# A change to a kernel

A Trainium2 kernel in raw Bass. Each change is traced through the code before it is run; then its result is given, and at the end why.

## The inputs

From the reference program:

~~~python
D_MODEL = 1024
BATCH = 1
SEQ = 512
DEPTH = 2
N_A = DEPTH // 2
N_B = DEPTH - N_A
N_DENSE = (DEPTH + 1) // 2
N_MOE = DEPTH // 2
POOL_WINDOWS = (2, 4, 8, 16)
N_POOL_GROUPS = len(POOL_WINDOWS)
GW = D_MODEL // N_POOL_GROUPS
HEAD_DIM = 64
N_HEADS = D_MODEL // HEAD_DIM
Q_BLOCK = 128
D_FF = 2816
N_EXPERTS = 8
TOP_K = 2
D_FF_EXPERT = 3584
EXPERT_BLOCK = 128
RMS_EPS = 1e-6
kernel_name = "yoco_pool_stickbreak_moe_trunk"
_drawn_inputs = setup_inputs
def setup_inputs(seed: int = 0) -> dict:
    key = jax.random.key(seed)
    ks = jax.random.split(key, 16)
    f32 = jnp.float32
    def nrm(k, shape, fan_in):
        return jax.random.normal(k, shape, f32) * (fan_in ** -0.5)
    def gain(k, shape):
        return 1.0 + 0.02 * jax.random.normal(k, shape, f32)
    return {
        "x": jax.random.normal(ks[0], (BATCH, SEQ, D_MODEL), f32),
        "g_mix": gain(ks[1], (DEPTH, D_MODEL)),
        "g_ffn": gain(ks[2], (DEPTH, D_MODEL)),
        "pool_w": nrm(ks[3], (N_A, N_POOL_GROUPS, GW, GW), GW),
        "pool_scale": gain(ks[4], (N_A, D_MODEL)),
        "g_kv": gain(ks[5], (D_MODEL,)),
        "w_kv": nrm(ks[6], (D_MODEL, 2 * D_MODEL), D_MODEL),
        "w_q": nrm(ks[7], (N_B, D_MODEL, D_MODEL), D_MODEL),
        "w_o": nrm(ks[8], (N_B, D_MODEL, D_MODEL), D_MODEL),
        "ffn_in": nrm(ks[9], (N_DENSE, D_MODEL, 2 * D_FF), D_MODEL),
        "ffn_out": nrm(ks[10], (N_DENSE, D_FF, D_MODEL), D_FF),
        "w_router": nrm(ks[11], (N_MOE, D_MODEL, N_EXPERTS), D_MODEL),
        "moe_in": nrm(ks[12], (N_MOE, N_EXPERTS, D_MODEL, 2 * D_FF_EXPERT), D_MODEL),
        "moe_out": nrm(ks[13], (N_MOE, N_EXPERTS, D_FF_EXPERT, D_MODEL), D_FF_EXPERT),
        "g_final": gain(ks[14], (D_MODEL,)),
    }
def setup_inputs(seed=0):
    import zlib
    import numpy as np
    out = dict(_drawn_inputs(seed))
    spreads = {}
    factors = {'g_kv': 3.289, 'g_final': 2.86}
    for name, (base, spread) in spreads.items():
        noise = np.random.default_rng([zlib.crc32(name.encode()), seed]).standard_normal(out[name].shape)
        drawn = base * np.exp(spread * noise) if base else spread * noise
        out[name] = __import__('jax').numpy.asarray(drawn.astype(out[name].dtype))
    for name, factor in factors.items():
        out[name] = (out[name] * factor).astype(out[name].dtype)
    return out
~~~

## The kernel

This version passes the check below. Parts that the changes do not touch are left out, as marked.

~~~python
from contextlib import ExitStack
import concourse.bass as bass
from concourse import mybir
F32 = mybir.dt.float32
F32R = mybir.dt.float32r
I32 = mybir.dt.int32
U32 = mybir.dt.uint32
ALU = mybir.AluOpType
ACT = mybir.ActivationFunctionType
AX_X = mybir.AxisListType.X
P = 128
def trunk(nc, x, g_mix, g_ffn, pool_w, pool_scale, g_kv, w_kv, w_q, w_o, ffn_in, ffn_out,
          w_router, moe_in, moe_out, g_final, out):
    _, T, D = x.shape
    DT, TT = D // P, T // P
    NG, GW = pool_w.shape[1], pool_w.shape[2]
    WINDOWS = (2, 4, 8, 16)
    FF = ffn_out.shape[1]
    NE, FE = moe_out.shape[1], moe_out.shape[2]
    HD = 64
    NH = D // HD
    EPS = 1e-6
    RING = 4
    SUB = 2048
    CW = SUB // DT
    AHEAD = 3
    F_TILES = FF // P
    F_HALF = (12, F_TILES - 12)
    S_POOL = 0
    S_FFN = 1
    S_IN = (S_FFN, S_FFN + F_HALF[0] + 8)
    S_OUT = (S_FFN + F_HALF[0], S_FFN + F_TILES + 8)
    S_K = S_FFN + F_TILES + 16
    S_V = S_K + 4
    S_Q = S_V + 4
    S_O = S_Q + 4
    S_MOE = S_O + 4
    NT = 144
    MAX_EXTRA = (2 * T - 1) // NT
    MAX_TASKS = NE + MAX_EXTRA
    FE_TILES = FE // P
    SUBS_IN = FE_TILES
    Q_OUT = D // 256
    SUBS_OUT = Q_OUT * 4
    FS = FE_TILES // 4
    SUBS_TASK = SUBS_IN + SUBS_OUT
    assert SUBS_TASK % RING == 0 and SUBS_IN % RING == 0
    with ExitStack() as ctx:
        base = 16512
        place = [base]
        def at(name, shape, dt, offset):
            return nc.alloc_sbuf_tensor_at(name, shape, dt, offset=offset)
        def take(nbytes):
            o = place[0]
            place[0] += nbytes
            return o
# ... lines 57 to 59 left out
        o_big = take(12 * T * 4 * 2)
        o_tmp = take(5 * T * 4)
        o_const = place[0]
# ... lines 63 to 72 left out
        PAD = WINDOWS[-1]
# ... lines 74 to 76 left out
        KT = at("KT", [P, DT, T], F32, o_big)
        QT = at("QT", [P, DT, T], F32, o_big + 16384)
        V = at("V", [P, TT, D], F32, o_big + 32768)
        SEG = {0: 0, 1: 512, 3: 896, 2: 1024}
        HC = 1280
        E = at("E", [P, 2, HC], F32, o_tmp)
# ... lines 83 to 86 left out
        def const(name, shape, dt=F32):
            n = 4
            for s in shape[1:]:
                n *= s
            return at(name, shape, dt, take((n + 31) // 32 * 32))
        NV = 6 * DT
        gains_in = at("gains_in", [NV, P], F32, o_tmp)
        gains = const("gains", [P, NV])
# ... lines 95 to 105 left out
        SLOTS = 2 * P
        o_pick = o_big
        pick = at("pick", [P, TT, SLOTS], F32, o_pick)
# ... lines 109 to 111 left out
        x_sel = at("x_sel", [P, 2, DT, NT], F32R, o_xT)
        hid = at("hid", [P, 2, FE_TILES, NT], F32R, o_xT + 2 * DT * NT * 4)
        o_yT = o_xT + 2 * (DT + FE_TILES) * NT * 4
        yT = at("yT", [P, 2, 2, SLOTS], F32, o_yT)
        assert o_yT + 4 * SLOTS * 4 <= o_big
        gate_s = at("gate_s", [P, 2, 2, NT], F32, o_tmp)
        up_s = at("up_s", [P, 2, 2, NT], F32, o_tmp + 4 * NT * 4)
        y_s = at("y_s", [P, 2, 2, NT], F32, o_tmp + 8 * NT * 4)
        TC = MAX_TASKS + 1
        o_t = [o_tmp]
        def table(name, shape, dt=F32):
            n = 4
            for k in shape[1:]:
                n *= k
            a = at(name, shape, dt, o_t[0])
            o_t[0] += (n + 31) // 32 * 32
            return a
        logits, top_v = table("logits", [P, TT, NE]), table("top_v", [P, TT, NE])
        top_i, top_f = table("top_i", [P, TT, NE], U32), table("top_f", [P, TT, NE])
        first, second = table("first", [P, TT, NE]), table("second", [P, TT, NE])
        chosen, gate_e = table("chosen", [P, TT, NE]), table("gate_e", [P, TT, NE])
        rank, row_e = table("rank", [P, TT, NE]), table("row_e", [P, TT, NE])
        gates = table("gates", [P, 4, TT])
        cnt = table("cnt", [P, NE])
        extra = table("extra", [P, 3, NE])
        cum = table("cum", [P, 4, NE + 4])
        before = table("before", [P, NE])
        n_f = table("n_f", [P, 1])
        is_mine = table("is_mine", [P, TC, NE])
        is_past = table("is_past", [P, 2, TC - NE, NE])
        start = table("start", [P, TC, NE])
        e_f = table("e_f", [P, TC])
        wide = table("wide", [P, TT, TC, NE])
        assert o_t[0] <= o_const
        pos = const("pos", [P, TT, TC])
        row_gate = const("row_gate", [P, TT, TC, 2])
        task_e = const("task_e", [P, TC], I32)
        n_tasks_i = const("n_tasks_i", [P, 1], I32)
        slot_iota = const("slot_iota", [P, NT])
        e_iota = const("e_iota", [P, NE])
        row0 = const("row0", [P, TT])
        spare_row = const("spare_row", [P, 2])
# ... lines 154 to 157 left out
        info = const("info", [P, 2, 2])
        info_t = const("info_t", [P, 2])
        info_row = const("info_row", [P, 2], I32)
        ss = const("ss", [P, TT])
        primed = const("primed", [P, 7])
        wait_holder = const("wait_holder", [P, 1])
        y2_dram = nc.dram_tensor("y2_dram", (2 * T + SLOTS, D), F32, kind="Internal").ap()
        y2_in = at("y2_in", [P, TT, 2, D], F32, o_xT)
        sq_out = at("sq_out", [P, 2, D], F32, o_xT + TT * 2 * D * 4)
        psum = ctx.enter_context(nc.psum_tensor("psum", [P, 8, T], F32))
        assert place[0] <= nc.sbuf_usable_end, place[0]
        def sem(name):
            return ctx.enter_context(nc.semaphore(name))
# ... lines 171 to 184 left out
        hp_step = sem("hp_step")
# ... lines 186 to 197 left out
        gap_ready, gap_exp, chosen_ready, ranks_done, tables_ready = (
            sem("gap_ready"), sem("gap_exp"), sem("chosen_ready"), sem("ranks_done"), sem("tables_ready"))
        cleared = sem("cleared")
        pick_ready, sel_done, sel_hi, sel_lo, info_done, info_ready = (
            sem("pick_ready"), sem("sel_done"), sem("sel_hi"), sem("sel_lo"), sem("info_done"),
            sem("info_ready"))
        g_half, g_summed, g_silu, u_half, u_summed, m_ready, mh_hi, mh_lo = (
            sem("g_half"), sem("g_summed"), sem("g_silu"), sem("u_half"), sem("u_summed"),
            sem("m_ready"), sem("mh_hi"), sem("mh_lo"))
        y_half, yT_ready, y_turned, y_kept, rows_stored = (
            sem("y_half"), sem("yT_ready"), sem("y_turned"), sem("y_kept"), sem("rows_stored"))
        y2_landed, sum_step, ss_ready, root_end, out_ready = (
            [sem(f"y2_landed{k}") for k in range(TT)], sem("sum_step"), sem("ss_ready"), sem("root_end"), sem("out_ready"))
        G_MIX, G_FFN, G_SCALE, G_KV = 0, 16, 32, 40
        def load(sp, c, dst, src, I=0):
            if not (isinstance(I, int) and c + 4 * I < RING):
                sp.wait_ge(lo_ready, c + 4 * I - RING + 1)
            sp.dma_start(dst, src).then_inc(raw_landed[c % RING], 16)
        def split_hi(act, c, I=0):
            act.wait_ge(raw_landed[c % RING], 16 * (c // RING + I + 1))
            if not (isinstance(I, int) and c + 4 * I < RING):
                act.wait_ge(w_used, c + 4 * I - RING + 1)
            act.activation(w_hi[:, c % RING, :], raw[:, c % RING, :], ACT.Copy).then_inc(hi_ready, 1)
        def split_lo(dve, c, I=0):
            dve.wait_ge(hi_ready, c + 4 * I + 1)
            dve.tensor_tensor(w_lo[:, c % RING, :], raw[:, c % RING, :],
                              w_hi[:, c % RING, :].bitcast(F32), ALU.subtract).then_inc(lo_ready, 1)
        def product(pe, o, whi, wlo, hi, lo, start, stop):
            pe.matmul(o, whi, hi, start=start, stop=False)
            pe.matmul(o, whi, lo, start=False, stop=False)
            return pe.matmul(o, wlo, hi, start=False, stop=stop)
        def w_tile(c, k, f, n=CW):
            s = slice(k * n + f * P, k * n + f * P + P)
            return w_hi[:, c % RING, s], w_lo[:, c % RING, s]
        def in_columns(w, c0, n=CW):
            return w.rearrange("(k p) n -> p k n", p=P)[:, :, c0:c0 + n]
        def sub3(c, k, n):
            return raw[:, c % RING, 0:k * n].rearrange("p (k n) -> p k n", k=k)
        def column_done(eng, c, f, I=0):
            eng.wait_ge(w_used if f else half_done, c + 4 * I + 1)
        def column_done_q(eng, m, I):
            eng.wait_ge(w_used if m % 2 else half_done, S_Q + m // 2 + I + 1)
        PAIRS = FE_TILES // 2
        C2 = S_MOE + SUBS_IN
        def task_loop(eng, body):
            eng.wait_ge(tables_ready, 1)
            n_tasks = eng.value_load(n_tasks_i[0:1, 0:1], min_val=NE, max_val=MAX_TASKS)
            with eng.Fori(0, MAX_TASKS) as t:
                with eng.If(t < n_tasks):
                    body(t)
            return n_tasks
        def head_z(h):
            return psum[:, 3 * (h % 2):3 * (h % 2) + 3, :].rearrange("p b t -> p (b t)")[:, 0:HC]
        block = ctx.enter_context(nc.Block())
        @block.sync
        def _(sp):
            for t in range(TT):
                sp.dma_start(x_in[:, t, :], x[0, t * P:(t + 1) * P, :]).then_inc(x_landed[t], 16)
            c = S_POOL
            load(sp, c, sub3(c, DT, GW), in_columns(pool_w[0].rearrange("g c n -> (g c) n"), 0))
# ... lines 258 to 275 left out
            def task_loads(t, e):
                w1 = moe_in[0][bass.ds(e, 1)].rearrange("a (k p) n -> p (a k) n", p=P)
                w2 = moe_out[0][bass.ds(e, 1)].rearrange("a (f p) n -> p (a f) n", p=P)
                T11 = t * (SUBS_TASK // RING)
                with sp.Fori(0, PAIRS // 2) as i:
                    for j in range(4):
                        c = S_MOE + j
                        load(sp, c, sub3(c, DT, CW),
                             w1[:, :, bass.ds(4 * P * i + ((j % 2) * FE + (j // 2) * CW), CW)], T11 + i)
                with sp.Fori(0, Q_OUT) as q:
                    for j in range(4):
                        load(sp, C2 + j, sub3(C2 + j, FS, CW),
                             w2[:, j * FS:(j + 1) * FS, bass.ds(CW * q, CW)], T11 + q)
            with sp.Fori(0, NE) as t:
                task_loads(t, t)
            sp.wait_ge(tables_ready, 1)
            n_tasks = sp.value_load(n_tasks_i[0:1, 0:1], min_val=NE, max_val=MAX_TASKS)
            with sp.Fori(NE, MAX_TASKS) as t:
                with sp.If(t < n_tasks):
                    task_loads(t, sp.value_load(task_e[0:1, bass.ds(t, 1)], min_val=0, max_val=NE - 1))
            for j in range(AHEAD):
                load(sp, S_MOE + j, raw[:, (S_MOE + j) % RING, 0:8], ffn_in[0, 0:P, 0:8], n_tasks * (SUBS_TASK // RING))
            sp.wait_ge(rows_stored, 32 * n_tasks + 32)
            sp.wait_ge(sel_lo, DT * n_tasks + DT)
            for k in range(TT):
                sp.dma_start(y2_in[:, k, :, :], y2_dram[2 * k * P:2 * (k + 1) * P, :]
                             .rearrange("(p two) d -> p two d", two=2)).then_inc(y2_landed[k], 16)
            for k in range(TT):
                sp.wait_ge(out_ready, k + 1)
                sp.dma_start(out[0, k * P:(k + 1) * P, :], x2_rows[:, k, :]).then_inc(stored, 16)
            sp.wait_ge(stored, 16 * TT)
        @block.gpsimd
        def _(pool):
# ... lines 309 to 342 left out
            pool.iota(e_iota[:, :], pattern=[[1, NE]], base=0, channel_multiplier=0, **f).then_inc(cleared, 1)
            pool.iota(row0[:, :], pattern=[[2 * P, TT]], base=1, channel_multiplier=2, **f).then_inc(cleared, 1)
            pool.iota(spare_row[:, :], pattern=[[P, 2]], base=2 * T + 1, channel_multiplier=1,
                      **f).then_inc(cleared, 1)
# ... lines 347 to 349 left out
            pool.wait_ge(o_added, DT)
            pool.memset(pick[:, :, NT:], 0.0).then_inc(cleared, 1)
            pool.memset(yT[:, :, :, NT:], 0.0).then_inc(cleared, 1)
            for h in range(2):
                c = slice(h * (D // 2), (h + 1) * (D // 2))
                pool.dma_start(g_row[:, c], g_final[c].partition_broadcast(P)).then_inc(rows_stored, 16)
            def task(t):
                with pool.Fori(0, PAIRS // 2) as i:
                    for p in range(2):
                        n = PAIRS * t + 2 * i + p
                        place_ = bass.ds(4 * i + 2 * p, 2)
                        pool.wait_ge(m_ready, n + 3)
                        pool.tensor_copy(hid[:, 0, place_, :], up_s[:, p, :, :]).then_inc(mh_hi, 1)
                        pool.wait_ge(mh_hi, n + 1)
                        pool.tensor_tensor(hid[:, 1, place_, :], up_s[:, p, :, :],
                                           hid[:, 0, place_, :].bitcast(F32), ALU.subtract).then_inc(mh_lo, 1)
                pool.wait_ge(y_kept, 4 * t + 6)
                pool.tensor_tensor(wait_holder[:, :], eps[:, :], eps[:, :], ALU.add)
                for b, n in enumerate((P, NT - P)):
                    pool.indirect_dma_start(
                        out=y2_dram[:, :],
                        out_offset=bass.IndirectOffsetOnAxis(ap=info_row[0:n, b:b + 1].bitcast(U32), axis=0),
                        in_=y_rows[0:n, b, :], in_offset=None).then_inc(rows_stored, 16)
            for k in range(2):
                pool.memset(ss[:, k:k + 1], 0.0).then_inc(mh_lo, 1)
# ... lines 375 to 383 left out
            def square(n, d):
                if d >= 2:
                    act.wait_ge(acc_step, 6 * (n - 1) + max(1, d - 2))
                elif n > 1:
                    act.wait_ge(sq_summed, n - 1)
                act.activation(tmp[:, d % 2, :], xT[:, d, :], ACT.Square).then_inc(sq_ready, 1)
            def root(n):
                act.wait_ge(sq_summed, n)
                act.activation(tmp[:, 2, :], psum[:, 0, :], ACT.Sqrt, bias=eps[:, :],
                               scale=1.0 / D).then_inc(root_ready, 1)
            def h_round(n):
                for d in range(DT):
                    act.wait_ge(hf_ready, DT * (n - 1) + d + 1)
                    act.activation(hT_hi[:, d, :], tmp[:, 3 + d % 2, :], ACT.Copy).then_inc(h_hi, 1)
# ... lines 398 to 419 left out
            def hidden(c, F, I):
                column_done(act, c, F % 2, I)
                if F >= 2 or not isinstance(I, int):
                    act.wait_ge(hm_ready, F + 4 * I - 1)
                act.activation(tmp[:, F % 2, :], psum[:, F % 2, :], ACT.Silu).then_inc(sil_ready, 1)
            def hidden_round(F, I, place_):
                act.wait_ge(hm_ready, F + 4 * I + 1)
                act.activation(place_, tmp[:, 3 + F % 2, :], ACT.Copy).then_inc(hid_hi_ready, 1)
# ... lines 428 to 438 left out
                def pair(p, I):
                    c = S_IN[half] + 2 * p + AHEAD
                    split_hi(act, c, I)
                    for f in range(2):
                        hidden(c - AHEAD, f0 + 2 * p + f, I)
                    split_hi(act, c + 1, I)
                    for f in range(2):
                        hidden_round(f0 + 2 * p + f, I, hid_hi[:, bass.ds(2 * p + f + 4 * I, 1), :]
                                     .rearrange("p a t -> p (a t)"))
# ... lines 448 to 480 left out
            def keep_q(m, I=0):
                column_done_q(act, m, I)
                act.activation(QT[:, bass.ds(m + 2 * I, 1), :].rearrange("p a t -> p (a t)"), psum[:, 7 if m else 6, :],
                               ACT.Copy, scale=HD ** -0.5).then_inc(proj_kept, 1)
# ... lines 485 to 487 left out
            def softplus_part(h, I):
                n, first_uses = h + 4 * I, isinstance(I, int) and h < 2
                act.wait_ge(z_done, n + 1)
                if not first_uses:
                    act.wait_ge(av_done, n - 1)
                e = E[:, h % 2, :]
                act.activation(e, head_z(h), ACT.Abs).then_inc(abs_ready, 1)
                act.wait_ge(abs_ready, n + 1)
                act.activation(e, e, ACT.Exp, scale=-1.0).then_inc(exp_ready, 1)
                act.wait_ge(exp_ready, n + 1)
                act.activation(e, e, ACT.Ln, bias=1.0).then_inc(ln_ready, 1)
            def weights(h, I):
                act.wait_ge(c_done, h + 4 * I + 1)
                act.activation(E[:, h % 2, :], head_z(h), ACT.Exp).then_inc(a_ready, 1)
            def o_round(p, I):
                act.wait_ge(av_done, 2 * p + 4 * I + 2)
                act.activation(oT_hi[:, bass.ds(p + 2 * I, 1), :].rearrange("p a t -> p (a t)"), psum[:, 6, :],
                               ACT.Copy).then_inc(o_hi_ready, 1)
# ... lines 506 to 537 left out
            def keep_x2(d):
                act.wait_ge(x2_turned, d + 1)
                act.activation(x2_rows[:, :, d * P:(d + 1) * P], psum[:, 6 + d % 2, :].rearrange("p (t f) -> p t f", t=TT),
                               ACT.Copy).then_inc(x2_kept, 1)
# ... lines 542 to 556 left out
            def select(t):
                for k in range(DT):
                    act.wait_ge(sel_done, DT * t + k + 1)
                    act.activation(x_sel[:, 0, k, :], psum[:, k % 4, 0:NT], ACT.Copy,
                                   scale=gains[:, G_FFN + DT + k:G_FFN + DT + k + 1]).then_inc(sel_hi, 1)
            select(0)
            def task(t):
                T11 = t * (SUBS_TASK // RING)
                with act.Fori(0, PAIRS // 2) as i:
                    for p in range(2):
                        n = PAIRS * t + 2 * i + p
                        c = S_MOE + 2 * p
                        split_hi(act, c + AHEAD, T11 + i)
                        column_done(act, c, 1, T11 + i)
                        act.wait_ge(m_ready, n + 1)
                        act.activation(gate_s[:, p, :, :], psum[:, 0:2, NT:2 * NT], ACT.Copy).then_inc(g_half, 1)
                        split_hi(act, c + 1 + AHEAD, T11 + i)
                        act.wait_ge(g_summed, n + 2)
                        act.activation(gate_s[:, p, :, :], gate_s[:, p, :, :], ACT.Silu).then_inc(g_silu, 1)
                        column_done(act, c + 1, 1, T11 + i)
                        act.wait_ge(mh_lo, n + 1)
                        act.activation(up_s[:, p, :, :], psum[:, 2:4, NT:2 * NT], ACT.Copy).then_inc(u_half, 1)
                for q in range(Q_OUT):
                    for j in range(4):
                        split_hi(act, C2 + 4 * q + j + AHEAD, T11)
                    column_done(act, C2 + 4 * q + 3, 1, T11)
                    b = 4 + 2 * (q % 2)
                    if q >= 2:
                        act.wait_ge(yT_ready, 4 * t + q - 1)
                    act.activation(y_s[:, q % 2, :, :], psum[:, b:b + 2, NT:2 * NT], ACT.Copy).then_inc(y_half, 1)
                select(t + 1)
# ... lines 588 to 598 left out
        def _(dve):
            steps = [0]
            def chained(i):
                steps[0] += 1
                i.then_inc(hp_step, 1)
                dve.wait_ge(hp_step, steps[0])
# ... lines 605 to 634 left out
            def add_squares(n, d):
                dve.wait_ge(sq_ready, DT * (n - 1) + d + 1)
                if d == 1:
                    i = dve.tensor_tensor(tmp[:, 2, :], tmp[:, 0, :], tmp[:, 1, :], ALU.add)
                else:
                    dve.wait_ge(acc_step, 6 * (n - 1) + d - 1)
                    i = dve.tensor_tensor(tmp[:, 2, :], tmp[:, 2, :], tmp[:, d % 2, :], ALU.add)
                i.then_inc(acc_step, 1)
            def rstd(n):
                dve.wait_ge(root_ready, n)
                dve.reciprocal(tmp[:, 2, :], tmp[:, 2, :]).then_inc(rstd_ready, 1)
                dve.wait_ge(rstd_ready, n)
            def normed(o, d, g):
                return dve.scalar_tensor_tensor(o, xT[:, d, :], gains[:, g + d:g + d + 1],
                                                tmp[:, 2, :], ALU.mult, ALU.mult)
            def h_minus(n, d):
                dve.wait_ge(h_hi, DT * n + d + 1)
                dve.tensor_tensor(hT_lo[:, d, :], tmp[:, 3 + d % 2, :], hT_hi[:, d, :].bitcast(F32),
                                  ALU.subtract).then_inc(h_lo, 1)
            def norm_tiles(n, g):
                for d in range(DT):
                    if d >= 2:
                        dve.wait_ge(h_lo, DT * n + d - 1)
                    normed(tmp[:, 3 + d % 2, :], d, g).then_inc(hf_ready, 1)
                    if d:
                        h_minus(n, d - 1)
                h_minus(n, DT - 1)
# ... lines 662 to 673 left out
            for half in range(2):
                nf = F_HALF[half]
                def pair(p, I):
                    c = S_IN[half] + 2 * p + AHEAD
                    split_lo(dve, c, I)
                    F = f0 + 2 * p
# ... lines 680 to 726 left out
            def softplus(h, I):
                n = h + 4 * I
                dve.wait_ge(ln_ready, n + 1)
                e, hi = E[:, h % 2, :], sp_hi[:, :]
                dve.scalar_tensor_tensor(e, head_z(h), 0.0, e, ALU.max, ALU.add).then_inc(sp_ready, 1)
                if h or not isinstance(I, int):
                    dve.wait_ge(c_done, n)
                dve.wait_ge(sp_ready, n + 1)
                dve.tensor_copy(hi, e).then_inc(sph_ready, 1)
                dve.wait_ge(sph_ready, n + 1)
                dve.tensor_tensor(sp_lo[:, :], e, hi.bitcast(F32), ALU.subtract).then_inc(spl_ready, 1)
            def o_minus(p, I):
                dve.wait_ge(o_hi_ready, p + 2 * I + 1)
                q = bass.ds(p + 2 * I, 1)
                flat = lambda a: a.rearrange("p a t -> p (a t)")
                dve.tensor_tensor(flat(oT_lo[:, q, :]), psum[:, 6, :], flat(oT_hi[:, q, :]).bitcast(F32),
                                  ALU.subtract).then_inc(o_lo_ready, 1)
            softplus(0, 0)
            softplus(1, 0)
# ... lines 746 to 759 left out
            for d in range(DT):
                column_done(dve, S_O + d // 2, d % 2)
                dve.tensor_tensor(xT[:, d, :], xT[:, d, :], psum[:, d % 4, :], ALU.add).then_inc(o_added, 1)
                if d % 2 and d >= 3:
                    split_lo(dve, S_MOE + (d - 3) // 2)
# ... lines 765 to 775 left out
            chained(i)
            dve.tensor_tensor(gates[:, 0, :], top_v[:, :, 1], top_v[:, :, 0], ALU.subtract).then_inc(gap_ready, 1)
            chained(dve.tensor_copy(top_f[:, :, :], top_i[:, :, :]))
            for t in range(TT):
                dve.tensor_scalar(first[:, t, :], e_iota[:, :], top_f[:, t, 0:1], None, ALU.is_equal)
                i = dve.tensor_scalar(second[:, t, :], e_iota[:, :], top_f[:, t, 1:2], None, ALU.is_equal)
            chained(i)
            dve.tensor_tensor(chosen[:, :, :], first[:, :, :], second[:, :, :], ALU.add).then_inc(chosen_ready, 1)
            def picks(table_, t):
                for k in range(TT):
                    slot = table_[:, k, bass.ds(t, 1)]
                    dve.tensor_scalar(pick[:, k, 0:NT], slot_iota[:, :], slot, None, ALU.is_equal)
                    i = dve.tensor_scalar(pick_r[:, k, :], slot_iota[:, :], slot, rstd_tok[:, k:k + 1],
                                          ALU.is_equal, ALU.mult)
                i.then_inc(pick_ready, 1)
            FAR = 8192.0
            dve.wait_ge(ranks_done, 1)
            chained(dve.scalar_tensor_tensor(rank[:, :, :], psum[:, 4, 0:TT * NE].rearrange("p (t e) -> p t e", e=NE),
                                             FAR, chosen[:, :, :], ALU.add, ALU.mult))
            chained(dve.tensor_scalar(rank[:, :, :], rank[:, :, :], -FAR, None, ALU.add))
            chained(dve.tensor_copy(cnt[:, :], psum[:, 4, 64:64 + NE]))
            dve.wait_ge(cleared, 7)
            picks(rank, 0)
            dve.wait_ge(gap_exp, 1)
            chained(dve.tensor_scalar(gates[:, 0, :], gates[:, 1, :], 1.0, None, ALU.add))
            chained(dve.reciprocal(gates[:, 2, :], gates[:, 0, :]))
            chained(dve.tensor_tensor(gates[:, 3, :], gates[:, 1, :], gates[:, 2, :], ALU.mult))
            for t in range(TT):
                i = dve.tensor_scalar(gate_e[:, t, :], second[:, t, :], gates[:, 3, t:t + 1], None, ALU.mult)
            chained(i)
            for t in range(TT):
                dve.scalar_tensor_tensor(gate_e[:, t, :], first[:, t, :], gates[:, 2, t:t + 1], gate_e[:, t, :],
                                         ALU.mult, ALU.add)
                i = dve.tensor_scalar(row_e[:, t, :], second[:, t, :], row0[:, t:t + 1], None, ALU.add)
            chained(i)
            ks = range(1, (T - 1) // NT + 1)
            chained(dve.tensor_scalar(extra[:, 0, :], cnt[:, :], float(NT), None, ALU.is_gt))
            for k in ks[1:]:
                chained(dve.scalar_tensor_tensor(extra[:, (k - 1) % 3, :], cnt[:, :], float(k * NT),
                                                 extra[:, (k - 2) % 3, :], ALU.is_gt, ALU.add))
            ex = extra[:, (ks[-1] - 1) % 3, :]
            chained(dve.memset(cum[:, :, :], 0.0))
            chained(dve.tensor_copy(cum[:, 0, 4:], ex))
            for r in range(3):
                chained(dve.tensor_tensor(cum[:, r + 1, 4:], cum[:, r, 4:], cum[:, r, 4 - 2 ** r:4 - 2 ** r + NE],
                                          ALU.add))
            upto = cum[:, 3, 4:]
            chained(dve.tensor_tensor(before[:, :], upto, ex, ALU.subtract))
            dve.tensor_scalar(n_f[:, :], cum[:, 3, 3 + NE:4 + NE], float(NE), None, ALU.add)
            XT = TC - NE
            for j in range(XT):
                dve.tensor_scalar(is_past[:, 0, j, :], upto, float(j), None, ALU.is_le)
                dve.tensor_scalar(is_past[:, 1, j, :], before[:, :], float(j), None, ALU.is_le)
                i = dve.tensor_scalar(start[:, NE + j, :], before[:, :], float(NT), float(1 - (1 + j) * NT),
                                      ALU.mult, ALU.add)
# ... lines 831 to 835 left out
            def over_tasks(a):
                return a[:, :, :].unsqueeze(2).to_broadcast([P, TT, TC, NE])
            def over_tokens(a):
                return a[:, :, :].unsqueeze(1).to_broadcast([P, TT, TC, NE])
            chained(dve.tensor_reduce(e_f[:, NE:], is_past[:, 0, :, :], AX_X, ALU.add))
            chained(dve.tensor_copy(e_f[:, 0:NE], e_iota[:, :]))
            chained(dve.tensor_scalar(e_f[:, :], e_f[:, :], float(NE - 1), None, ALU.min))
            chained(dve.tensor_copy(task_e[:, :], e_f[:, :]))
            chained(dve.tensor_copy(n_tasks_i[:, :], n_f[:, :]))
            chained(dve.tensor_tensor(wide[:, :, :, :], over_tasks(rank), over_tokens(start), ALU.add))
            chained(dve.tensor_tensor(wide[:, :, :, :], wide[:, :, :, :], over_tokens(is_mine), ALU.mult))
            chained(dve.tensor_reduce(pos[:, :, :], wide[:, :, :, :], AX_X, ALU.add))
            chained(dve.tensor_scalar(pos[:, :, :], pos[:, :, :], -1.0, None, ALU.add))
            for n, a in enumerate((row_e, gate_e)):
                chained(dve.tensor_tensor(wide[:, :, :, :], over_tasks(a), over_tokens(is_mine), ALU.mult))
                chained(dve.tensor_reduce(row_gate[:, :, :, n], wide[:, :, :, :], AX_X, ALU.add))
            dve.memset(primed[:, 0:1], 0.0).then_inc(tables_ready, 1)
            for k, first_count in enumerate((m_ready, m_ready, y_kept, y_kept, g_summed, u_summed)):
                dve.memset(primed[:, k + 1:k + 2], 0.0).then_inc(first_count, 1)
            dve.wait_ge(g_summed, 1)
            def select(t):
                for k in range(DT):
                    dve.wait_ge(sel_hi, DT * t + k + 1)
                    dve.scalar_tensor_tensor(x_sel[:, 1, k, :], psum[:, k % 4, 0:NT],
                                             gains[:, G_FFN + DT + k:G_FFN + DT + k + 1],
                                             x_sel[:, 0, k, :].bitcast(F32), ALU.mult, ALU.subtract).then_inc(sel_lo, 1)
            def keep_rows(t, q):
                dve.wait_ge(y_turned, 4 * t + q + 1)
                b = 4 + 2 * (q % 2)
                cols = slice(q * CW, (q + 1) * CW)
                dve.tensor_scalar(y_rows[:, 0, cols], psum[:, b, 0:CW], info[:, 0, 1:2], None, ALU.mult)
                dve.tensor_scalar(y_rows[0:NT - P, 1, cols], psum[0:NT - P, b, CW:2 * CW],
                                  info[0:NT - P, 1, 1:2], None, ALU.mult).then_inc(y_kept, 1)
            select(0)
            def task(t):
                T11 = t * (SUBS_TASK // RING)
                dve.wait_ge(info_done, t + 1)
                dve.wait_ge(y_kept, 4 * t + 2)
                dve.tensor_copy(info[:, :, :], psum[:, 5, 0:4].rearrange("p (a b) -> p a b", a=2)).then_inc(info_ready, 1)
                with dve.Fori(0, PAIRS // 2) as i:
                    for p in range(2):
                        n = PAIRS * t + 2 * i + p
                        c = S_MOE + 2 * p
                        split_lo(dve, c + AHEAD, T11 + i)
                        dve.wait_ge(g_half, n + 1)
                        dve.tensor_tensor(gate_s[:, p, :, :], gate_s[:, p, :, :], psum[:, 0:2, 0:NT],
                                          ALU.add).then_inc(g_summed, 1)
                        split_lo(dve, c + 1 + AHEAD, T11 + i)
                        dve.wait_ge(u_half, n + 1)
                        dve.tensor_tensor(up_s[:, p, :, :], up_s[:, p, :, :], psum[:, 2:4, 0:NT],
                                          ALU.add).then_inc(u_summed, 1)
                        dve.wait_ge(g_silu, n + 1)
                        dve.wait_ge(u_summed, n + 2)
                        dve.tensor_tensor(up_s[:, p, :, :], up_s[:, p, :, :], gate_s[:, p, :, :],
                                          ALU.mult).then_inc(m_ready, 1)
                dve.wait_ge(rows_stored, 32 * t + 32)
                dve.wait_ge(info_ready, 3 * t + 1)
                dve.scalar_tensor_tensor(info_t[:, :], info[:, :, 0], 0.0, spare_row[:, :],
                                         ALU.is_equal, ALU.mult).then_inc(info_ready, 1)
                dve.wait_ge(info_ready, 3 * t + 2)
                dve.scalar_tensor_tensor(info_row[:, :], info[:, :, 0], -1.0, info_t[:, :],
                                         ALU.add, ALU.add).then_inc(info_ready, 1)
                for q in range(Q_OUT):
                    for j in range(4):
                        split_lo(dve, C2 + 4 * q + j + AHEAD, T11)
                        if j == 1 and q:
                            keep_rows(t, q - 1)
                        if j == 1 and q == 0:
                            picks(pos, t + 1)
                    dve.wait_ge(y_half, 4 * t + q + 1)
                    b = 4 + 2 * (q % 2)
                    dve.tensor_tensor(yT[:, q % 2, :, 0:NT], y_s[:, q % 2, :, :], psum[:, b:b + 2, 0:NT],
                                      ALU.add).then_inc(yT_ready, 1)
                select(t + 1)
                keep_rows(t, Q_OUT - 1)
            task_loop(dve, task)
            def finish(k):
                dve.wait_ge(root_end, k + 1)
                chained(dve.reciprocal(ss[:, k:k + 1], ss[:, k:k + 1]))
                dve.scalar_tensor_tensor(x2_rows[:, k, :], x2_rows[:, k, :], ss[:, k:k + 1], g_row[:, :],
                                         ALU.mult, ALU.mult).then_inc(out_ready, 1)
            for k in range(TT):
                dve.wait_ge(y2_landed[k], 16)
                dve.tensor_tensor(y2_in[:, k, 0, :], y2_in[:, k, 0, :], y2_in[:, k, 1, :],
                                  ALU.add).then_inc(sum_step, 1)
                dve.wait_ge(sum_step, 2 * k + 1)
                dve.tensor_tensor(x2_rows[:, k, :], x2_rows[:, k, :], y2_in[:, k, 0, :], ALU.add).then_inc(sum_step, 1)
                if k:
                    finish(k - 1)
            finish(TT - 1)
        @block.tensor
        def _(pe):
# ... lines 928 to 948 left out
            def norm(n):
                pe.wait_ge(acc_step, 6 * n)
                pe.matmul(psum[:, 0, :], ones[:, :], tmp[:, 2, :], start=True, stop=False)
                pe.wait_ge(sq_ready, DT * n)
                pe.matmul(psum[:, 0, :], ones[:, :], tmp[:, 1, :], start=False, stop=True).then_inc(sq_summed, 1)
# ... lines 954 to 965 left out
            for half in range(2):
                nf = F_HALF[half]
                def pair(p, I):
                    for u in range(2):
                        c = S_IN[half] + 2 * p + u
                        pe.wait_ge(lo_ready, c + 4 * I + 1)
                        for f in range(2):
                            F = f0 + 2 * p + f
# ... lines 974 to 988 left out
                for q in range(4):
                    for s in range(2):
# ... lines 991 to 994 left out
                        for dd in range(2):
# ... lines 996 to 998 left out
                            for f in range(nf // 2):
                                F = s * (nf // 2) + f
# ... lines 1001 to 1037 left out
            def q_part(m, half):
                c = S_Q + m // 2
                if half == 0:
                    pe.wait_ge(lo_ready, c + 1)
                    pe.wait_ge(proj_kept, 3 * DT + max(m - 1, 0) + (m > 1))
                for k in range(4 * half, 4 * half + 4):
                    if m == 0:
                        pe.wait_ge(h_lo, 3 * DT + k + 1)
                    i = product(pe, psum[:, 7 if m else 6, :], *w_tile(c, k, m % 2), hT_hi[:, k, :],
                                hT_lo[:, k, :], k == 0, k == DT - 1)
                if half:
                    i.then_inc(w_used if m % 2 else half_done, 1)
# ... lines 1050 to 1123 left out
            i.then_inc(ranks_done, 1)
            def select(t):
                pe.wait_ge(pick_ready, t + 1)
                for k in range(DT):
                    if k >= 4:
                        pe.wait_ge(sel_lo, DT * t + k - 3)
                    for u in range(TT):
                        i = pe.matmul(psum[:, k % 4, 0:NT], x2_rows[:, u, k * P:(k + 1) * P], pick_r[:, u, :],
                                      start=u == 0, stop=u == TT - 1)
                    i.then_inc(sel_done, 1)
            pe.wait_ge(x2_kept, DT)
            select(0)
            def two(o, c, k, f, x, start_, stop_):
                wh, wl = w_tile(c, k, f)
                both = o.rearrange("p (a n) -> p a n", a=2)
                if stop_:
                    pe.matmul(o[:, 0:NT], wl, x[:, 0, :], start=False, stop=False, skip_group_check=True)
                    return pe.matmul(both, wh, x, start=False, stop=True, skip_group_check=True)
                pe.matmul(both, wh, x, start=start_, stop=False, skip_group_check=True)
                return pe.matmul(o[:, 0:NT], wl, x[:, 0, :], start=False, stop=False, skip_group_check=True)
            def turn(t, q):
                pe.wait_ge(yT_ready, 4 * t + q + 1)
                b = 4 + 2 * (q % 2)
                for part in range(2):
                    for dd in range(2):
                        o = (2 * part + dd) * P
                        i = pe.transpose(psum[:, b, o:o + P], yT[:, q % 2, dd, part * P:(part + 1) * P], ident[:, :])
                i.then_inc(y_turned, 1)
            def task(t):
                T11 = t * (SUBS_TASK // RING)
                pe.wait_ge(sel_lo, DT * t + DT)
                for part in range(2):
                    for u in range(TT):
                        i = pe.matmul(psum[:, 5, 2 * part:2 * part + 2], pick[:, u, part * P:(part + 1) * P],
                                      row_gate[:, u, bass.ds(t, 1), :].rearrange("p a b -> p (a b)"),
                                      start=u == 0, stop=u == TT - 1)
                i.then_inc(info_done, 1)
                with pe.Fori(0, PAIRS // 2) as i_:
                    for p in range(2):
                        n = PAIRS * t + 2 * i_ + p
                        for u in range(2):
                            c = S_MOE + 2 * p + u
                            pe.wait_ge(lo_ready, c + 4 * (T11 + i_) + 1)
                            pe.wait_ge(u_summed if u else g_summed, n + 1)
                            for f in range(2):
                                for k in range(DT):
                                    i = two(psum[:, 2 * u + f, 0:2 * NT], c, k, f, x_sel[:, :, k, :], k == 0, k == DT - 1)
                                i.then_inc(w_used if f else half_done, 1)
                pe.wait_ge(info_ready, 3 * t + 1)
                for q in range(Q_OUT):
                    pe.wait_ge(y_kept, 4 * t + q + 1)
                    for j in range(4):
                        c = C2 + 4 * q + j
                        pe.wait_ge(lo_ready, c + 4 * T11 + 1)
                        if q == 0:
                            pe.wait_ge(mh_lo, PAIRS * t + 2 + (FS * (j + 1) + 1) // 2)
                        for dd in range(2):
                            for f in range(FS):
                                i = two(psum[:, 4 + 2 * (q % 2) + dd, 0:2 * NT], c, f, dd, hid[:, :, FS * j + f, :],
                                        j == 0 and f == 0, j == 3 and f == FS - 1)
                            i.then_inc(w_used if dd else half_done, 1)
                        if j == 0 and q:
                            turn(t, q - 1)
                pe.wait_ge(g_summed, PAIRS * t + PAIRS + 1)
                pe.wait_ge(u_summed, PAIRS * t + PAIRS + 1)
                select(t + 1)
                turn(t, Q_OUT - 1)
            task_loop(pe, task)
_OUTS = [((1, 512, 1024), "float32")]
_INS = ["x", "g_mix", "g_ffn", "pool_w", "pool_scale", "g_kv", "w_kv", "w_q", "w_o", "ffn_in", "ffn_out",
        "w_router", "moe_in", "moe_out", "g_final"]
def kernel(**inputs):
# ... lines 1196 to 1201 left out
    for name in _INS:
        a = _np.ascontiguousarray(inputs[name])
        arrays[f"in_{name}_dram"] = a
        args.append(nc.dram_tensor(f"in_{name}_dram", a.shape, _mybir.dt.from_np(a.dtype), kind="ExternalInput").ap())
    for i, (shape, dtype) in enumerate(_OUTS):
        dt = _mybir.dt.from_np(_np.dtype(dtype))
        args.append(nc.dram_tensor(f"out_{i}_dram", shape, dt, kind="ExternalOutput").ap())
# ... lines 1209 to 1212 left out
~~~

## The check

Each version is built for the chip and then run in the instruction-level simulator with its race detector on. The run must end, and the outputs must be finite and agree with the reference within bounds. A version can fail by a data race, a semaphore race, a deadlock, NaN or inf, wrong values, a read of memory that it has not written, or a refusal by the build. The simulator fills memory that was never written with NaN and refuses most reads of bytes that still belong to an earlier tile. The race detector takes semaphore waits and drains, with what follows from them, as order. Queue order serves between TensorE's matmuls and transposes, except in the row-tile case below; on another engine it does not order a compute instruction's write after an earlier compute instruction's read, whatever the distance. It also counts as data races, when nothing orders them, two engines on one PSUM bank and 32-partition quadrant, reads included; two matmuls from different row tiles of one tiling mode into one bank and quadrant; and two Pool instructions in which different Q7 cores both read or both write the same 16 partitions, the cores being counted from each operand's start partition. A wait on an engine's compute instruction covers its earlier compute instructions. Most reads of SBUF or PSUM bytes last written under another tensor's name are refused, padding included.

## Change 1, to the kernel above

~~~diff
--- before.py
+++ after.py
@@ -118,7 +118,7 @@
         up_s = at("up_s", [P, 2, 2, NT], F32, o_tmp + 4 * NT * 4)
         y_s = at("y_s", [P, 2, 2, NT], F32, o_tmp + 8 * NT * 4)
         TC = MAX_TASKS + 1
-        o_t = [o_tmp]
+        o_t = [o_pick + 2 * TT * SLOTS * 4 + 3 * D * 4]
         def table(name, shape, dt=F32):
             n = 4
             for k in shape[1:]:
@@ -142,7 +142,7 @@
         start = table("start", [P, TC, NE])
         e_f = table("e_f", [P, TC])
         wide = table("wide", [P, TT, TC, NE])
-        assert o_t[0] <= o_const
+        assert o_t[0] <= o_big + 32768
         pos = const("pos", [P, TT, TC])
         row_gate = const("row_gate", [P, TT, TC, 2])
         task_e = const("task_e", [P, TC], I32)
@@ -288,7 +288,7 @@
                              w2[:, j * FS:(j + 1) * FS, bass.ds(CW * q, CW)], T11 + q)
             with sp.Fori(0, NE) as t:
                 task_loads(t, t)
-            sp.wait_ge(tables_ready, 1)
+            sp.wait_ge(tables_ready, 2)
             n_tasks = sp.value_load(n_tasks_i[0:1, 0:1], min_val=NE, max_val=MAX_TASKS)
             with sp.Fori(NE, MAX_TASKS) as t:
                 with sp.If(t < n_tasks):
@@ -796,18 +796,6 @@
             chained(dve.tensor_copy(cnt[:, :], psum[:, 4, 64:64 + NE]))
             dve.wait_ge(cleared, 7)
             picks(rank, 0)
-            dve.wait_ge(gap_exp, 1)
-            chained(dve.tensor_scalar(gates[:, 0, :], gates[:, 1, :], 1.0, None, ALU.add))
-            chained(dve.reciprocal(gates[:, 2, :], gates[:, 0, :]))
-            chained(dve.tensor_tensor(gates[:, 3, :], gates[:, 1, :], gates[:, 2, :], ALU.mult))
-            for t in range(TT):
-                i = dve.tensor_scalar(gate_e[:, t, :], second[:, t, :], gates[:, 3, t:t + 1], None, ALU.mult)
-            chained(i)
-            for t in range(TT):
-                dve.scalar_tensor_tensor(gate_e[:, t, :], first[:, t, :], gates[:, 2, t:t + 1], gate_e[:, t, :],
-                                         ALU.mult, ALU.add)
-                i = dve.tensor_scalar(row_e[:, t, :], second[:, t, :], row0[:, t:t + 1], None, ALU.add)
-            chained(i)
             ks = range(1, (T - 1) // NT + 1)
             chained(dve.tensor_scalar(extra[:, 0, :], cnt[:, :], float(NT), None, ALU.is_gt))
             for k in ks[1:]:
@@ -821,7 +809,29 @@
                                           ALU.add))
             upto = cum[:, 3, 4:]
             chained(dve.tensor_tensor(before[:, :], upto, ex, ALU.subtract))
-            dve.tensor_scalar(n_f[:, :], cum[:, 3, 3 + NE:4 + NE], float(NE), None, ALU.add)
+            chained(dve.tensor_scalar(n_f[:, :], cum[:, 3, 3 + NE:4 + NE], float(NE), None, ALU.add))
+            dve.tensor_copy(n_tasks_i[:, :], n_f[:, :]).then_inc(tables_ready, 1)
+            for k, first_count in enumerate((m_ready, m_ready, y_kept, y_kept, g_summed, u_summed)):
+                dve.memset(primed[:, k + 1:k + 2], 0.0).then_inc(first_count, 1)
+            def select(t):
+                for k in range(DT):
+                    dve.wait_ge(sel_hi, DT * t + k + 1)
+                    dve.scalar_tensor_tensor(x_sel[:, 1, k, :], psum[:, k % 4, 0:NT],
+                                             gains[:, G_FFN + DT + k:G_FFN + DT + k + 1],
+                                             x_sel[:, 0, k, :].bitcast(F32), ALU.mult, ALU.subtract).then_inc(sel_lo, 1)
+            select(0)
+            dve.wait_ge(gap_exp, 1)
+            chained(dve.tensor_scalar(gates[:, 0, :], gates[:, 1, :], 1.0, None, ALU.add))
+            chained(dve.reciprocal(gates[:, 2, :], gates[:, 0, :]))
+            chained(dve.tensor_tensor(gates[:, 3, :], gates[:, 1, :], gates[:, 2, :], ALU.mult))
+            for t in range(TT):
+                i = dve.tensor_scalar(gate_e[:, t, :], second[:, t, :], gates[:, 3, t:t + 1], None, ALU.mult)
+            chained(i)
+            for t in range(TT):
+                dve.scalar_tensor_tensor(gate_e[:, t, :], first[:, t, :], gates[:, 2, t:t + 1], gate_e[:, t, :],
+                                         ALU.mult, ALU.add)
+                i = dve.tensor_scalar(row_e[:, t, :], second[:, t, :], row0[:, t:t + 1], None, ALU.add)
+            chained(i)
             XT = TC - NE
             for j in range(XT):
                 dve.tensor_scalar(is_past[:, 0, j, :], upto, float(j), None, ALU.is_le)
@@ -841,7 +851,6 @@
             chained(dve.tensor_copy(e_f[:, 0:NE], e_iota[:, :]))
             chained(dve.tensor_scalar(e_f[:, :], e_f[:, :], float(NE - 1), None, ALU.min))
             chained(dve.tensor_copy(task_e[:, :], e_f[:, :]))
-            chained(dve.tensor_copy(n_tasks_i[:, :], n_f[:, :]))
             chained(dve.tensor_tensor(wide[:, :, :, :], over_tasks(rank), over_tokens(start), ALU.add))
             chained(dve.tensor_tensor(wide[:, :, :, :], wide[:, :, :, :], over_tokens(is_mine), ALU.mult))
             chained(dve.tensor_reduce(pos[:, :, :], wide[:, :, :, :], AX_X, ALU.add))
@@ -850,15 +859,6 @@
                 chained(dve.tensor_tensor(wide[:, :, :, :], over_tasks(a), over_tokens(is_mine), ALU.mult))
                 chained(dve.tensor_reduce(row_gate[:, :, :, n], wide[:, :, :, :], AX_X, ALU.add))
             dve.memset(primed[:, 0:1], 0.0).then_inc(tables_ready, 1)
-            for k, first_count in enumerate((m_ready, m_ready, y_kept, y_kept, g_summed, u_summed)):
-                dve.memset(primed[:, k + 1:k + 2], 0.0).then_inc(first_count, 1)
-            dve.wait_ge(g_summed, 1)
-            def select(t):
-                for k in range(DT):
-                    dve.wait_ge(sel_hi, DT * t + k + 1)
-                    dve.scalar_tensor_tensor(x_sel[:, 1, k, :], psum[:, k % 4, 0:NT],
-                                             gains[:, G_FFN + DT + k:G_FFN + DT + k + 1],
-                                             x_sel[:, 0, k, :].bitcast(F32), ALU.mult, ALU.subtract).then_inc(sel_lo, 1)
             def keep_rows(t, q):
                 dve.wait_ge(y_turned, 4 * t + q + 1)
                 b = 4 + 2 * (q % 2)
@@ -866,12 +866,19 @@
                 dve.tensor_scalar(y_rows[:, 0, cols], psum[:, b, 0:CW], info[:, 0, 1:2], None, ALU.mult)
                 dve.tensor_scalar(y_rows[0:NT - P, 1, cols], psum[0:NT - P, b, CW:2 * CW],
                                   info[0:NT - P, 1, 1:2], None, ALU.mult).then_inc(y_kept, 1)
-            select(0)
+            def rows_of_slots(t):
+                dve.wait_ge(info_done, t + 1)
+                dve.wait_ge(y_kept, 4 * t + 2)
+                dve.tensor_copy(info[:, :, :], psum[:, 0, 0:4].rearrange("p (a b) -> p a b", a=2)).then_inc(info_ready, 1)
+                dve.wait_ge(rows_stored, 32 * t + 32)
+                dve.wait_ge(info_ready, 3 * t + 1)
+                dve.scalar_tensor_tensor(info_t[:, :], info[:, :, 0], 0.0, spare_row[:, :],
+                                         ALU.is_equal, ALU.mult).then_inc(info_ready, 1)
+                dve.wait_ge(info_ready, 3 * t + 2)
+                dve.scalar_tensor_tensor(info_row[:, :], info[:, :, 0], -1.0, info_t[:, :],
+                                         ALU.add, ALU.add).then_inc(info_ready, 1)
             def task(t):
                 T11 = t * (SUBS_TASK // RING)
-                dve.wait_ge(info_done, t + 1)
-                dve.wait_ge(y_kept, 4 * t + 2)
-                dve.tensor_copy(info[:, :, :], psum[:, 5, 0:4].rearrange("p (a b) -> p a b", a=2)).then_inc(info_ready, 1)
                 with dve.Fori(0, PAIRS // 2) as i:
                     for p in range(2):
                         n = PAIRS * t + 2 * i + p
@@ -888,19 +895,13 @@
                         dve.wait_ge(u_summed, n + 2)
                         dve.tensor_tensor(up_s[:, p, :, :], up_s[:, p, :, :], gate_s[:, p, :, :],
                                           ALU.mult).then_inc(m_ready, 1)
-                dve.wait_ge(rows_stored, 32 * t + 32)
-                dve.wait_ge(info_ready, 3 * t + 1)
-                dve.scalar_tensor_tensor(info_t[:, :], info[:, :, 0], 0.0, spare_row[:, :],
-                                         ALU.is_equal, ALU.mult).then_inc(info_ready, 1)
-                dve.wait_ge(info_ready, 3 * t + 2)
-                dve.scalar_tensor_tensor(info_row[:, :], info[:, :, 0], -1.0, info_t[:, :],
-                                         ALU.add, ALU.add).then_inc(info_ready, 1)
                 for q in range(Q_OUT):
                     for j in range(4):
                         split_lo(dve, C2 + 4 * q + j + AHEAD, T11)
                         if j == 1 and q:
                             keep_rows(t, q - 1)
                         if j == 1 and q == 0:
+                            rows_of_slots(t)
                             picks(pos, t + 1)
                     dve.wait_ge(y_half, 4 * t + q + 1)
                     b = 4 + 2 * (q % 2)
@@ -1149,16 +1150,19 @@
                         o = (2 * part + dd) * P
                         i = pe.transpose(psum[:, b, o:o + P], yT[:, q % 2, dd, part * P:(part + 1) * P], ident[:, :])
                 i.then_inc(y_turned, 1)
-            def task(t):
-                T11 = t * (SUBS_TASK // RING)
-                pe.wait_ge(sel_lo, DT * t + DT)
+            def slot_info(t):
+                pe.wait_ge(g_summed, PAIRS * t + PAIRS + 1)
+                pe.wait_ge(tables_ready, 2)
                 for part in range(2):
                     for u in range(TT):
-                        i = pe.matmul(psum[:, 5, 2 * part:2 * part + 2], pick[:, u, part * P:(part + 1) * P],
+                        i = pe.matmul(psum[:, 0, 2 * part:2 * part + 2], pick[:, u, part * P:(part + 1) * P],
                                       row_gate[:, u, bass.ds(t, 1), :].rearrange("p a b -> p (a b)"),
                                       start=u == 0, stop=u == TT - 1)
                 i.then_inc(info_done, 1)
+            def task(t):
+                T11 = t * (SUBS_TASK // RING)
                 with pe.Fori(0, PAIRS // 2) as i_:
+                    pe.wait_ge(sel_lo, DT * t + DT)
                     for p in range(2):
                         n = PAIRS * t + 2 * i_ + p
                         for u in range(2):
@@ -1169,7 +1173,6 @@
                                 for k in range(DT):
                                     i = two(psum[:, 2 * u + f, 0:2 * NT], c, k, f, x_sel[:, :, k, :], k == 0, k == DT - 1)
                                 i.then_inc(w_used if f else half_done, 1)
-                pe.wait_ge(info_ready, 3 * t + 1)
                 for q in range(Q_OUT):
                     pe.wait_ge(y_kept, 4 * t + q + 1)
                     for j in range(4):
@@ -1184,6 +1187,8 @@
                             i.then_inc(w_used if dd else half_done, 1)
                         if j == 0 and q:
                             turn(t, q - 1)
+                        if j == 0 and q == 0:
+                            slot_info(t)
                 pe.wait_ge(g_summed, PAIRS * t + PAIRS + 1)
                 pe.wait_ge(u_summed, PAIRS * t + PAIRS + 1)
                 select(t + 1)
~~~

### Trace

1. Hunks in order.
- `o_t` base moves from `o_tmp` to `o_pick + 2 * TT * SLOTS * 4 + 3 * D * 4`, with limit `o_big + 32768`; every tensor made by `table` moves.
- SP waits `tables_ready` 2 instead of 1.
- DVE: the gate block moves later. `n_f` is chained, and `n_tasks_i` is copied early with a `tables_ready` increment. The six priming memsets and `select(0)` move up, and `wait_ge(g_summed, 1)` goes.
- DVE: `rows_of_slots` collects the info work, reads PSUM bank 0 instead of 5, and runs at q=0, j=1 before `picks(pos, t + 1)`.
- PE: `slot_info` writes bank 0 after q=0, j=0. The `sel_lo` wait enters the Fori, and the `info_ready` wait goes.

2. Space. TT=4, SLOTS=256, D=1024, so the offset is 8192+12288 = 20480 past `o_big`. With MAX_EXTRA = 1023//144 = 7, MAX_TASKS = 15 and TC = 16, the sizes are: ten [4,8] tables 1280, gates 64, cnt 32, extra 96, cum 192, before 32, n_f 32, is_mine/is_past/start 1536, e_f 64, wide 2048. The sum is 5376, ending at 25856, below 32768. The build assertion holds.

3. Who else owns o_big+20480..25856? `QT` spans 16384..32768. pick takes the first 4096. The declarations of pick_r, y_rows and g_row are left out, but their used shapes need 4096+8192+4096, ending exactly at 20480. Could a table be written while PE still reads QT? The tables belong to routing, after the `o_added` additions. Those wait for the output projection, which PE issues after attention. The wait on a PE instruction covers its earlier ones, so QT is dead. Each moved table is still written under its own name before use: `cum` by memset, `e_f` in two parts, `cnt` from bank 4. The `is_mine` lines are left out and unchanged.

4. Why the tables had to move: ACT now enters task 0 while DVE still computes gates. `gate_s`, `up_s` and `y_s` cover 3*4*144*4 = 6912 bytes from `o_tmp`. No table is there now, so ACT's `gate_s` write, freed by the early m_ready prime, hits only older tmp/E bytes. ACT waits `m_ready` 1, a DVE increment after all earlier DVE use of them. PE's use is covered by `column_done`.

5. `tables_ready`. The first increment follows a chained `n_f`, and the copied integer is what the `task_loop` users load after 1. `task_e` is read by SP after 2; that increment comes from the later `primed[:, 0:1]` memset, behind the chained table writes. `row_gate` is read by PE after its own wait for 2. Can different increments meet one wait? Both are DVE's, in FIFO order, so each threshold has one meaning.

6. Removed `dve.wait_ge(g_summed, 1)`. Does any later DVE operation depend on it? The chained `n_f` wait covers everything before it. After that come a write of `n_tasks_i`, memsets of separate primed columns, and `x_sel[:, 1]`. That last one is preceded by `sel_hi` waits, and nothing unwaited reads these bytes. The following `gates[:, 0]` overwrite has an earlier chained read and `gap_exp` before it. Closed.

7. Does early `select(0)` block? `picks(rank, 0)` gives pick_ready 1, PE issues k=0..3, ACT rounds, DVE subtracts, and PE k=4 needs sel_lo 1. ACT's gap exponential lies in left-out lines, but whichever side of ACT's `select(0)` it sits, DVE's `select(0)` no longer requires `gap_exp`, and `gap_ready` was incremented earlier. No cycle there.

8. Bank 0 before `slot_info(t)`. PAIRS=14. The wait is `g_summed` 14t+15, the prime plus 14(t+1) sums. For t=0 that is 15, for t=7 it is 113, for t=14 it is 211. The final sum waits for ACT's `g_half`, so both readers of bank 0 have finished. The two parts are sequential groups; the second `start` clears only bits and leaves data, as the Trainium skill's PSUM page states.

9. Bank 0 after `slot_info`. The `info_ready` wait is gone: may `select(t + 1)` overwrite or collide with DVE's `tensor_copy(info...)`? PE's select waits `pick_ready` t+2. The increment sits on the last instruction of `picks(pos, t + 1)`, after `rows_of_slots(t)` on DVE. A wait on it covers the info copy. Meanwhile ACT reads only banks 4 to 7 in the q loop. Closed.

10. `pick` bytes. `slot_info(t)` reads pick, and `picks(pos, t + 1)` overwrites it. The helper waits `info_done` t+1 first, which also covers PE's older `pick_r` reads in `select(t)`. The columns from NT are zeroed by Pool, behind DVE's `cleared` 7, and reach PE through `pick_ready`.

11. Progress at q=0. DVE's `split_lo` for C2+3 and C2+4 precedes the info wait. ACT's C2+4 needs w_used C2+1 (plus 4*T11), which PE's j=0 supplies, and PE goes straight to `slot_info`. In `slot_info` PE needs from DVE only finished sums and, in task 0, `tables_ready` 2, which DVE posts before entering its task. PE's j=0 needs mh_lo 14t+6 from Pool, fed by completed m_ready. PE's j=1 uses C2+1, split already. No cycle.

12. info and row stores. `rows_of_slots(t)` waits y_kept 4t+2 (prime 2 plus 4t), so `keep_rows(t-1, 3)` has read info. It also waits rows_stored 32t+32: for t=0 the two g_row loads, for t=1 64, for t=14 480. Pool's previous stores need y_kept 4(t-1)+6 = 4t+2, already reached. info_ready counts 3t+1 and 3t+2 order the three operations. `keep_rows(t, 0)` comes at q=1 with info already waited for. Pool's indirect DMA waits y_kept 4t+6, later than `info_row`.

13. Bank 5, formerly guarded by `info_ready`. At q=0 PE writes banks 4 and 5. Bank 4's last reader is `keep_rows(t-1, 2)`, count 4t+1, exactly the wait. Bank 5's last reader is the yT sum for q=2, passed by `turn(t-1, 2)`. In task 0, bank 4's rank and cnt reads precede the y_kept primes.

14. The `sel_lo` wait inside Fori has a constant threshold per task and repeats harmlessly. At i_=0 it still precedes the first write over banks 0..3 and the first read of `x_sel`. The last select's count DT*n_tasks+DT still feeds SP.

15. Weighing: no fault found. The riskiest new access is DVE's bank 0 info read against PE's `select(t + 1)`, closed by `pe.wait_ge(pick_ready, t + 1)` at t+1 with picks placed after `rows_of_slots(t)`. The residual doubt is the left-out placement lines around o_big. The forecast is a pass.

Verdict before the run: it passes the check (chance of passing: 84 in 100).

### Result

The version passed the check.

## Why change 1 passed

A near version failed with a data race:

~~~text
RaceCondition: Single-core race (core 0)
WRITE(gate_s_89) without proper synchronization with prior op READ(first_96) which is DVE instruction #351, but this WRITE is only synchronized with DVE instructions through #343.
Prior Instruction I-2434 : DVE TensorScalarPtr wait:S[hp_step]>=28 out=[dt.float32@gate_e_99_set:[[32, 128], [1, 8]]] in=[dt.float32@first_96_set:[[32, 128], [1, 8]], dt.float32@gates_102_set+8:[[16, 128], [1, 1]], dt.float32@gate_e_99_set:[[32, 128], [1, 8]]] op0=AluOpType.mult reverse0=False op1=AluOpType.add reverse1=False apply_transpose=False is_tensor_scalar_addr=False is_scalar_tensor_tensor=True is_tensor_tensor_scan=False negate_second_output=False 
[cut]
~~~

From that version to this one:

~~~diff
--- before.py
+++ after.py
@@ -119,5 +119,5 @@
         y_s = at("y_s", [P, 2, 2, NT], F32, o_tmp + 8 * NT * 4)
         TC = MAX_TASKS + 1
-        o_t = [o_tmp]
+        o_t = [o_pick + 2 * TT * SLOTS * 4 + 3 * D * 4]
         def table(name, shape, dt=F32):
             n = 4
@@ -143,5 +143,5 @@
         e_f = table("e_f", [P, TC])
         wide = table("wide", [P, TT, TC, NE])
-        assert o_t[0] <= o_const
+        assert o_t[0] <= o_big + 32768
         pos = const("pos", [P, TT, TC])
         row_gate = const("row_gate", [P, TT, TC, 2])
~~~

The change lets the other engines enter task 0 early: the `m_ready` primes and `select(0)` now stand before the gate block, while DVE still works on the routing tables. The easiest place to break is the scratch at `o_tmp`. ACT's write of `gate_s` waits `act.wait_ge(m_ready, n + 1)`, for n=0 the first prime, which covers only earlier DVE work. The line that keeps it right is `o_t = [o_pick + 2 * TT * SLOTS * 4 + 3 * D * 4]`: the tables span 20480 to 25856 from `o_big`, away from `gate_s`, `up_s` and `y_s` (6912 bytes from `o_tmp`).

The near version kept `o_t = [o_tmp]`. There `first` lies at bytes 512 to 640, inside the first half of `gate_s` (0 to 1152). The message names that pair: ACT's WRITE(gate_s_89) against READ(first_96) in DVE #351, ordered only through #343. The reader is the `gate_e` instruction, which now follows `select(0)`. Counting back from #351, the message's read for t=0, come four `gate_e` scalings, the multiply, the reciprocal and the add (#350 to #344), so #343 is the last instruction of `select(0)`. Its `sel_lo` increment reaches ACT through PE's `pe.wait_ge(sel_lo, DT * t + DT)` and ACT's `column_done`; the primes stand earlier still.

The rule, from the message and the check, is that a write needs a semaphore path after an earlier read on another engine. The info matmul's move to bank 0 holds too: `g_summed` 14t+15 frees the bank, and `pick_ready` t+2 puts `select(t + 1)` behind the info copy.

On a chip. No chip run of this version is shown, and a pass in the simulator leaves that open.

The trace in hindsight. The forecast was right. Step 4 decided it: it named the tables' move as what makes the early `gate_s` write safe, and step 2's 5376 bytes and end at 25856 recount correctly. Step 4's "hits only older tmp/E bytes" is false: `gains_in` was also placed at `o_tmp`, long dead by then. Step 6's "an earlier chained read" of `gates[:, 0]` is false: the earlier printed DVE access is the `ALU.subtract` write, and its reader is likely ACT's exponential in left-out lines. Step 3's 4096 bytes for `pick_r` are not its used shape: `pick_r[:, k, :]` is written from `slot_iota[:, :]`, NT = 144 wide, which needs 4*144*4 = 2304 bytes; 4096 is the size of `pick`. Step 3 also rested on unprinted placements of `pick_r`, `y_rows` and `g_row`, and step 7 partly on ACT's unprinted gap lines. The pass settles both doubts for the simulator. The waits in steps 8 to 13 recount correctly.

To carry over. When priming increments or a first stage are moved ahead of other work on the same engine, list every buffer that the released engines write and check whether its bytes alias scratch which the delayed work still reads or writes.
